# A change to a kernel

A Trainium2 kernel in Tile. Each change is traced through the code before it is run; then its result is given, and at the end why.

## The inputs

From the reference program:

~~~python
D_MODEL = 1024
BATCH = 1
SEQ = 1024
DEPTH = 2
DEC_BATCH = 8
DEC_SEQ = 1
PAST_LEN = 8192
PAGE_SIZE = 128
HEAD_DIM = 64
MIX_W = D_MODEL
GROUP_W = MIX_W // 4
N_NSA_HEADS = GROUP_W // HEAD_DIM
N_NSA_KV = 1
NSA_G = N_NSA_HEADS // N_NSA_KV
L_CMP = 32
L_SLC = 64
N_SEL = 16
WINDOW = 512
CMP_HID = 4 * HEAD_DIM
Q_BLOCK = 64
N_HG_HEADS = GROUP_W // HEAD_DIM
HG_DK = HEAD_DIM
HG_DV = HEAD_DIM
HG_CHUNK = 64
POOL_SIZES = (2, 4, 8, 16)
POOL_CH = GROUP_W // len(POOL_SIZES)
POOL_BUF = max(POOL_SIZES) - 1
N_MEM = 256
N_MEM_HEADS = 4
MEM_HD = GROUP_W // N_MEM_HEADS
ROPE_THETA = 10000.0
EPS = 1e-6
IN_WIDTHS = (N_NSA_HEADS * HEAD_DIM, 6 * N_NSA_KV * HEAD_DIM, 3 * N_NSA_HEADS,
             GROUP_W, GROUP_W, GROUP_W, GROUP_W, GROUP_W, MIX_W)
IN_W = sum(IN_WIDTHS)
kernel_name = 'hybrid_nsa_hgrn2_pool_memory_decode_step'
~~~

The reference program's inputs, by name, type and shape:

~~~text
x_prompt: float32 [1, 1024, 1024]
x_sample: float32 [8, 1, 1024]
mem_prompt: float32 [1, 256, 1024]
cache_nsa: float32 [2, 640, 128, 4, 1, 64]
cache_nsa_win: float32 [2, 8, 512, 2, 1, 64]
state_hgrn: float32 [2, 8, 4, 64, 64]
state_pool: float32 [2, 8, 15, 256]
cache_mem: float32 [2, 8, 256, 2, 4, 64]
page_table: int32 [8, 64]
norm_g: float32 [2, 1024]
w_in: float32 [2, 1024, 2956]
w_out: float32 [2, 1024, 1024]
nsa_qn: float32 [2, 64]
nsa_kn: float32 [2, 3, 64]
cmp_pe: float32 [2, 2, 32, 64]
cmp_w1: float32 [2, 2, 2048, 256]
cmp_w2: float32 [2, 2, 256, 64]
hg_lb: float32 [2, 256]
hg_on: float32 [2, 256]
pool_w: float32 [2, 4, 64, 64]
pool_scale: float32 [2, 256]
mem_norm: float32 [2, 1024]
w_mem_kv: float32 [2, 1024, 512]
mem_qn: float32 [2, 64]
mem_kn: float32 [2, 64]
~~~

## The kernel

This version passes the check below. Parts that the changes do not touch are left out, as marked.

~~~python
import math
import numpy as np
import concourse.bass as bass
import concourse.tile as tile
from concourse import mybir
from concourse.bass import ds
F32 = mybir.dt.float32
F32R = mybir.dt.float32r
BF = mybir.dt.bfloat16
I32 = mybir.dt.int32
U32 = mybir.dt.uint32
U8 = mybir.dt.uint8
# ... lines 13 to 16 left out
PSUM = bass.MemoryType.PSUM
# ... lines 18 to 33 left out
def _const_array():
    cols = {}
    parts = []
    at = 0
    def put(name, a):
# ... lines 39 to 43 left out
        parts.append(full)
# ... lines 45 to 72 left out
        same = (i[:, None] // (2 * lv)) == (i[None, :] // (2 * lv))
# ... lines 74 to 78 left out
class Lane:
    def __init__(self, pool, pre, alias=None, own=None, **tags):
        self.pool, self.pre, self.alias, self.own, self.tags = pool, pre, alias or {}, own or {}, tags
        self.at, self.use = {}, {}
    def __call__(self, tag):
        tag = self.alias.get(tag, tag)
        if tag == "h" and hasattr(self, "x"):
            return self.x("x")
        if tag in self.own:
            ps = self.own[tag][:self.use.get(tag)]
            self.at[tag] = self.at.get(tag, -1) + 1
            pool, cols, bufs = ps[self.at[tag] % len(ps)], 512, 1
        else:
            pool, (cols, bufs) = self.pool, self.tags[tag]
        return pool.tile([128, cols], F32, name=f"{self.pre}{tag}", tag=f"{self.pre}{tag}", bufs=bufs)
class Net:
# ... lines 95 to 137 left out
    def setup(self, ctx):
        tc, nc, a = self.tc, self.nc, self.a
        self.cp = ctx.enter_context(tc.tile_pool(name="const", bufs=1))
        self.dp = ctx.enter_context(tc.tile_pool(name="dram", bufs=1, space=DRAM))
        self.cst = self.cp.tile([128, NCONST], F32, name="cst")
        self.ident = self.c("ident")
        self.identr = self.cp.tile([128, 128], F32R, name="identr")
        self.mdiag = self.cp.tile([128, 128], F32R, name="mdiagr")
        self.mfar = self.cp.tile([128, 128], F32R, name="mfarr")
        self.lev = {lv: self.cp.tile([128, 128], U8, name=f"levm{lv}") for lv in LEVELS}
        self.half = self.cp.tile([128, 1], F32, name="half")
        nc.vector.memset(self.half, 0.5)
        self.ones = self.cp.tile([128, 128], F32, name="ones")
        nc.vector.memset(self.ones, 1.0)
        self.pts = self.cp.tile([1, NB * PAGES], I32, name="pts")
        self.idxc = self.cp.tile([128, L, NB * PAGES // 4], I32, name="idxc")
# ... lines 154 to 166 left out
        self.zero = self.cp.tile([128, 1], F32, name="zero")
# ... lines 168 to 197 left out
    def lane_pe(self, i0):
        return [i for i in self.nc.cur_bb.bb.instructions[i0:] if i.engine == ET.PE]
# ... lines 200 to 213 left out
        st = xp.tile([128, 4], F32, name="xst")
# ... lines 215 to 306 left out
        nc = self.nc
        w_in = self.a["w_in"][l]
        for n, m in enumerate(mts, 1 if self.steps else 0):
            c0, (kind, j) = self.MT[m]
            w = self.load_w(wp, w_in[:, c0:c0 + 128], 128, **kw)
            for c in range(3):
                ps = self.lane("x" if self.steps and 3 * n + c >= 9 and (3 * n + c) % 2 else "a")[:, :344]
                sl = slice(344 * c, 344 * c + 344)
                for k in range(KT):
                    with self.after(1.04 * (3 * n + c + k / 8 - 18) / 24):
                        self.mm3(ps, w[0][:, k], w[1][:, k], self.hTh[:, k, sl], self.hTl[:, k, sl], k == 0, k == KT - 1)
                fo = xp.tile([128, 344], F32, name="fo")
                if kind == "z":
                    th = xp.tile([128, 344], F32, name="fth")
                    nc.scalar.copy(fo, ps)
                    nc.scalar.activation(th, fo, AF.Tanh, scale=0.5)
                    nc.vector.scalar_tensor_tensor(fo, th, 1.0, fo, op0=OP.add, op1=OP.mult)
                else:
                    nc.scalar.copy(fo, ps)
                nc.sync.dma_start((self.zd if kind == "z" else self.hfd)[j][:, sl], fo)
    def headnorm(self, x, gain, pool, tag):
        nc = self.nc
        p, h = x.shape[0], x.shape[1]
        sq = pool.tile([128, h, 64], F32, name=f"{tag}sq")[:p]
        st = pool.tile([128, 3, h], F32, name=f"{tag}st")[:p]
        nc.vector.tensor_tensor(sq, x, x, op=OP.mult)
        nc.vector.tensor_reduce(st[:, 0], sq, axis=AX.X, op=OP.add)
        nc.vector.tensor_scalar(st[:, 1], st[:, 0], 1.0 / 64, EPS, op0=OP.mult, op1=OP.add)
        self.rsqrt(st[:, 2], st[:, 1], pool, f"{tag}rs")
        nc.vector.tensor_tensor(x, x, st[:, 2].unsqueeze(2).to_broadcast([p, h, 64]), op=OP.mult)
        if gain is not None:
            g = gain.unsqueeze(1).to_broadcast([p, h, 64]) if len(gain.shape) == 2 else gain
            nc.vector.tensor_tensor(x, x, g, op=OP.mult)
    def post_qkv(self, l, qkv, g, xp):
        nc, a = self.nc, self.a
        ts = slice(3 * g, 3 * g + 3)
        stq = xp.tile([128, 3, 7], F32, name="stq")
        st2 = xp.tile([128, 21], F32, name="st2")
        rsq = xp.tile([128, 21], F32, name="rsq")
        sq = xp.tile([128, 3, 4, 64], F32, name="sq", bufs=1)
        q4 = qkv[:, :, 0:256].rearrange("p t (h d) -> p t h d", d=64)
        k6 = qkv[:, :, 256:640].rearrange("p t (h two d) -> p t h two d", two=2, d=64)
        k3 = k6[:, :, :, 0]
        nc.vector.tensor_tensor(sq, q4, q4, op=OP.mult)
        nc.vector.tensor_reduce(stq[:, :, 0:4], sq, axis=AX.X, op=OP.add)
        nc.vector.tensor_tensor(sq[:, :, 0:3], k3, k3, op=OP.mult)
        nc.vector.tensor_reduce(stq[:, :, 4:7], sq[:, :, 0:3], axis=AX.X, op=OP.add)
        nc.vector.tensor_scalar(st2, stq.rearrange("p t h -> p (t h)"), 1.0 / 64, EPS, op0=OP.mult, op1=OP.add)
        self.rsqrt(rsq, st2, xp, "rsq")
        rv = rsq.rearrange("p (t h) -> p t h", h=7)
        for (x, h0, h, gain) in ((q4, 0, 4, self.qn), (k3, 4, 3, self.kn)):
            gb = gain.unsqueeze(1).to_broadcast([128, 3, h, 64])
            nc.vector.tensor_tensor(x, x, rv[:, :, h0:h0 + h].unsqueeze(3).to_broadcast([128, 3, h, 64]), op=OP.mult)
            nc.vector.tensor_tensor(x, x, gb, op=OP.mult)
            t1 = xp.tile([128, 3, 4, 32], F32, name="rp1", bufs=1)[:, :, :h]
            t2 = xp.tile([128, 3, 4, 32], F32, name="rp2", bufs=1)[:, :, :h]
            cs = self.cos[:, ts].unsqueeze(2).to_broadcast([128, 3, h, 32])
            sn = self.sin[:, ts].unsqueeze(2).to_broadcast([128, 3, h, 32])
            x1, x2 = x[:, :, :, 0:32], x[:, :, :, 32:64]
            t3 = xp.tile([128, 3, 4, 32], F32, name="rp3", bufs=1)[:, :, :h]
            nc.vector.tensor_tensor(t1, x1, cs, op=OP.mult)
            nc.vector.tensor_tensor(t2, x2, sn, op=OP.mult)
            nc.vector.tensor_tensor(t3, x2, cs, op=OP.mult)
            nc.vector.tensor_tensor(x2, x1, sn, op=OP.mult)
            nc.vector.tensor_tensor(x1, t1, t2, op=OP.subtract)
            nc.vector.tensor_tensor(x2, x2, t3, op=OP.add)
        for i in range(3 * g, 3 * g + 3):
            if i < NT:
                nc.sync.dma_start(a["o_nsa_p"][l, 0, i * 128:(i + 1) * 128].rearrange("t c o d -> t (c o d)"),
                                  qkv[:, i - 3 * g, 256:512])
                nc.sync.dma_start(self.kvd[i * 128:(i + 1) * 128], qkv[:, i - 3 * g, 256:384])
                if i >= 4:
                    nc.sync.dma_start(a["o_win_p"][l, 0, (i - 4) * 128:(i - 3) * 128].rearrange("t c o d -> t (c o d)"),
                                      qkv[:, i - 3 * g, 512:640])
            else:
                nc.sync.dma_start(a["o_nsa_s"][l, :, 0].rearrange("b c o d -> b (c o d)"), qkv[:NB, i - 3 * g, 256:512])
                nc.sync.dma_start(a["o_win_s"][l, :, WIN - 1].rearrange("b c o d -> b (c o d)"), qkv[:NB, i - 3 * g, 512:640])
            nc.sync.dma_start(self.qkvd[:, i], qkv[:, i - 3 * g, 0:640])
    def sm_unit(self, S, out, nm, sm):
        self.nc.scalar.activation(out, S, AF.Exp, bias=nm, accum_out=sm)
# ... lines 387 to 405 stand in the diff
        nc, a = self.nc, self.a
        pe = wp.tile([16, 2, 2, 64], F32, name="pe")
        peT = wp.tile([128, 2, 16], F32, name="peT")
        for t in range(2):
            for o in range(2):
                nc.sync.dma_start(pe[:, t, o], a["cmp_pe"][l, t].rearrange("(q two) d -> two q d", two=2)[o if t == 0 else 1 - o])
        ps = self.psT()
        for t in range(2):
            self.tr(ps[:, t * 16:t * 16 + 16], pe[:, t].rearrange("q o d -> q (o d)"))
        nc.vector.tensor_copy(peT.rearrange("p t q -> p (t q)"), ps[:, :32])
        return peT
    def cw2(self, l, xp, w2f):
        nc, a = self.nc, self.a
        w2 = xp.tile([128, 2, 2, 2, 64], F32R, name="w2", bufs=1)
        w2h, w2l = w2[:, :, :, 0], w2[:, :, :, 1]
        w2f = w2f.rearrange("p (t k d) -> p t k d", t=2, k=2)
        nc.sync.dma_start(w2f, a["cmp_w2"][l].rearrange("t (k p) d -> p t k d", p=128))
        self.split(w2h, w2l, w2f, 0.5)
        return w2
# ... lines 425 to 434 stand in the diff
                    nc.sync.dma_start(wf[o * 64:o * 64 + 64], src[o if t == 0 else 1 - o][:, 8 * c:8 * c + 8])
                for h in range(2):
                    hs = slice(4 * h, 4 * h + 4)
                    self.split(w1[t][c][0][:, hs], w1[t][c][1][:, hs], wf[:, hs], lo_eng=("dve", "pool")[c])
        w2 = self.cw2(l, cp["s"], cp["s"].tile([128, 256], F32, name="xs", bufs=2))
        return w1, None, w2, None, self.cbias
    def cload(self, l, u, g, xp, rb):
        nc, a = self.nc, self.a
        parts = []
        for h in range(2):
            n = 6 if h == 0 or u is None else 8
            R = xp.tile([128, 2, n, 64], F32, name=f"R{n}", tag=f"R{n}", bufs=rb if u is not None else 2)
            c1 = n // 2
            dst = R.rearrange("p a (t s) d -> p a t s d", s=c1)[:, :, :, 0:2].rearrange("p a t s d -> p a t (s d)")
            if n == 8:
                at = (u * 4 + g) * 2
                rows = a["cache_nsa"].rearrange("l p (t two) c o d -> (l p t) (two c o d)", two=2)
                for j in range(2):
                    nc.gpsimd.indirect_dma_start(R[:, j].rearrange("p c d -> p (c d)"), None, rows,
                                                 bass.IndirectOffsetOnAxis(ap=self.idxc[:, l, at + j:at + j + 1], axis=0))
            else:
                if u is not None:
                    at = u * 32 + g * 8
                    pages = []
                    for e, a0, an in ((ET.SP, 0, 2), (ET.Activation, 2, 2)):
                        _, p = nc.values_load_multi_w_load_instructions(
                            self.pts[0:1, at + a0:at + a0 + an], engines=[e], min_val=0, max_val=NPHYS - 1,
                            skip_runtime_bounds_check_because="page table entries index the cache's pages")
                        pages += p
                for j in range(4):
                    if u is not None:
                        src = a["cache_nsa"][l, ds(pages[j], 1), :, 0:2, 0, :].rearrange("o (p t) c d -> (o p) t (c d)", t=2)
                    else:
                        t0 = (4 * h + j) * 128
                        src = self.kvd[t0:t0 + 128].rearrange("(p t) d -> p t d", t=2)
                    (nc.scalar if j >= 2 else nc.sync).dma_start(dst[(j % 2) * 64:(j % 2) * 64 + 64, j // 2], src)
            Rs = R.rearrange("p a (t s) d -> p a t s d", s=3) if n == 6 else \
                R[:, :, 1:7].rearrange("p a (t s) d -> p a t s d", s=3)
            nc.vector.tensor_copy(Rs[:, :, :, 2], R[:, :, 0:2])
            parts += [(R[:, pr, c1 - 1:c1 + 1], R[:, pr, c1 + 1:c1 + 3]) for pr in range(2)]
# ... lines 475 to 488 stand in the diff
                pv = ps.rearrange("p (b r) -> p r b", r=16)
                hi = X[t][0][:, :, g * 32:g * 32 + 32]
                lo = X[t][1][:, :, g * 32:g * 32 + 32]
                nc.scalar.copy(hi, pv)
                nc.vector.tensor_tensor(lo, pv, hi.bitcast(F32), op=OP.subtract)
        return X
    def cmm(self, X, W, t):
        ps = self.lane("h")
        for q in range(16):
            w = W[0][t][q // 8]
            self.mm3(ps[:, :256], X[0][:, q], X[1][:, q], w[0][:, q % 8], w[1][:, q % 8], q == 0, q == 15)
        return ps
    def csilu(self, hid, n, bB, xp):
        nc = self.nc
        hh = xp.tile([128, 2, 2, 128], F32R, name="hh", bufs=1)
        hl = xp.tile([128, 2, 2, 128], F32R, name="hl", bufs=1)
        for t in range(2):
            xs = xp.tile([128, 256], F32, name="xs", bufs=2)
            th = xp.tile([128, 256], F32, name="xth", bufs=2)
            if bB is None:
                xs = hid[t][:32]
            else:
                nc.vector.tensor_tensor(xs[:n], hid[t][:n, :256], bB[:n, t], op=OP.add)
            nc.scalar.activation(th[:n], xs[:n], AF.Tanh, scale=0.5)
            nc.vector.scalar_tensor_tensor(xs[:n], th[:n], 1.0, xs[:n], op0=OP.add, op1=OP.mult)
            ps = self.psT()
            pv = ps[:, :256].rearrange("p (k b) -> p k b", k=2)[:, :, :n]
            for k in range(2):
                self.tr(pv[:, k], xs[:n, k * 128:k * 128 + 128])
            nc.scalar.copy(hh[:, t, :, :n], pv)
            nc.vector.tensor_tensor(hl[:, t, :, :n], pv, hh[:, t, :, :n].bitcast(F32), op=OP.subtract)
        return hh, hl
    def cout(self, hh, hl, n, W):
        w2 = W[2]
        w2h, w2l = w2[:, :, :, 0], w2[:, :, :, 1]
        pk = self.lane("h")
        for k in range(2):
            self.mm3(pk[:64, :n], w2h[:, 0, k], w2l[:, 0, k], hh[:, 0, k, :n], hl[:, 0, k, :n], k == 0, k == 1)
        mm = self.nc.tensor.matmul
        for k in range(2):
            mm(pk[:n, 128:256], hh[:, 1, k, :n], w2[:, 1, k].rearrange("p e d -> p (e d)"), start=k == 0, stop=k == 1)
            if k == 0:
                for j in range(2):
                    mm(pk[:n, 128:192], hl[:, 1, j, :n], w2h[:, 1, j], start=False, stop=False)
        return pk
    def ctail(self, l, u, hid, W, xp):
        nc = self.nc
        hh, hl = self.csilu(hid, 128, W[4], xp)
        pk = self.cout(hh, hl, 128, W)
        ko = xp.tile([64, 128], F32, name="ko")
        vo = xp.tile([128, 64], F32, name="vo")
        nc.scalar.copy(ko, pk[:64, :128])
        nc.scalar.copy(vo, pk[:, 192:256])
        nc.vector.tensor_tensor(vo, pk[:, 128:192], vo, op=OP.add)
        nc.sync.dma_start(self.kctd[l, u // 2][:, u % 2 * 128:u % 2 * 128 + 128], ko)
        nc.sync.dma_start(self.vcd[l, u], vo)
    def cprompt(self, l, wp, xp, other):
        nc, a = self.nc, self.a
        peT = self.cpe(l, wp)
        w2 = self.cw2(l, wp, wp.tile([128, 256], F32, name="w2f"))
        R = self.cload(l, None, 0, xp, 1)
        hid = []
        for t in range(2):
            X = xp.tile([128, 16, 33], F32, name="Xp")
            nc.vector.tensor_copy(X[:, :, 32], peT[:, t])
            ps = self.psT()
            for pr in range(4):
                self.tr(ps[:, pr * 128:pr * 128 + 128], R[pr][t].rearrange("p s d -> p (s d)"))
            nc.vector.tensor_tensor(X[:, :, :32], ps.rearrange("p (b r) -> p r b", r=16),
                                    peT[:, t].unsqueeze(2).to_broadcast([128, 16, 32]), op=OP.add)
            w1 = a["cmp_w1"][l, t].rearrange("(q two d) h -> two d q h", two=2, d=64)
            hp = self.lane("h")
            for c in range(4):
                wf = xp.tile([128, 4, 256], F32, name="pwf", bufs=3)
                for o in range(2):
                    nc.sync.dma_start(wf[o * 64:o * 64 + 64], w1[o if t == 0 else 1 - o][:, 4 * c:4 * c + 4])
                for q in range(4):
                    nc.tensor.matmul(hp[:33, :256], X[:, 4 * c + q], wf[:, q], start=c + q == 0, stop=c == 3 and q == 3)
                for _ in range([0, 2, 4, 6].count(4 * t + c)):
                    next(other, None)
            hs = xp.tile([33, 256], F32, name="phs")
            nc.vector.tensor_copy(hs, hp[:33, :256])
            hid.append(hs)
            pb = self.psT()
            nc.tensor.matmul(pb[:, :256], self.ones[32:33], hs[32:33], start=True, stop=True)
            nc.scalar.copy(self.cbias[:, t], pb[:, :256])
        hh, hl = self.csilu(hid, 32, None, xp)
        pk = self.cout(hh, hl, 32, (None, None, w2))
        nc.vector.tensor_copy(self.Kc.rearrange("p e s n -> p (e s n)"), self.zero.to_broadcast([128, 128]))
        for e in range(2):
            hs = slice(e * 64, e * 64 + 64)
            nc.scalar.copy(self.Kc[0:64, e, 0], pk[:64, :32])
            nc.scalar.copy(self.Kc[64:128, e, 0], pk[:64, :32])
            nc.vector.tensor_tensor(self.Kc[hs, e, 1], pk[:64, :32], self.Kc[0:64, e, 0].bitcast(F32), op=OP.subtract)
        vc = wp.tile([32, 64], F32, name="vcp")
        nc.scalar.copy(vc, pk[:32, 192:256])
        nc.vector.tensor_tensor(vc, pk[:32, 128:192], vc, op=OP.add)
        nc.vector.tensor_copy(self.VcP, self.zero.to_broadcast([128, 128]))
        nc.scalar.copy(self.VcP[:32, 0:64], vc)
        nc.vector.tensor_tensor(self.VcP[:32, 64:128], vc, self.VcP[:32, 0:64].bitcast(F32), op=OP.subtract)
# ... lines 589 to 609 left out
    def nsa_prep(self, i, KV, mcmp, wk):
# ... lines 611 to 637 left out
        cp = self.psT()[:, :256].rearrange("p (h s n) -> p h s n", s=2, n=32)
        for h in range(4):
            nc.tensor.matmul(cp[:, h], QS[:, h], self.Kc[:, h % 2].rearrange("p s n -> p (s n)"), start=True, stop=True)
        bc = [128, 4, 32]
        nc.vector.tensor_tensor(Pc, cp[:, :, 0], mcmp[:, i * 32:i * 32 + 32].unsqueeze(1).to_broadcast(bc), op=OP.add)
        nc.vector.tensor_tensor(Pc, cp[:, :, 1], Pc, op=OP.add)
        cm = wk.tile([128, 4], F32, name="cmx")
        nc.vector.tensor_reduce(cm, Pc, axis=AX.X, op=OP.max)
        nc.vector.tensor_tensor(Pc, Pc, cm.unsqueeze(2).to_broadcast(bc), op=OP.subtract)
        nc.scalar.activation(Pc, Pc, AF.Exp)
        nc.vector.tensor_reduce(cm, Pc, axis=AX.X, op=OP.add)
# ... lines 649 to 655 left out
    def nsa_unit(self, i, hp, QS, KV, Pc, wk, oT):
# ... lines 657 to 660 left out
        w0 = max(0, i - 4) * 128
        nw = nk - w0
        Pt = wk.tile([128, 2, 1664], F32, name="P")
        C = 1 if i < 4 else 2
        st = wk.tile([128, 4, 4, 2], F32, name="nst")
        nm, sm, ex, wg = [st[:, r, :, :C] for r in range(4)]
        chunks = []
        for e in range(2):
            h = 2 * hp + e
            for br in range(2):
                n = nw if br else nk
                c1 = n if C == 1 else (384 if br else 512)
                for c, (c0, m) in enumerate(((0, c1), (c1, n - c1))[:C]):
                    S = self.psS()[:, :m]
                    ks = slice(w0 * br + c0, w0 * br + c0 + m)
# ... lines 676 to 683 left out
                    nc.vector.tensor_reduce(one(nm), S, axis=AX.X, op=OP.max, negate=True)
                    p = Pt[:, e, 1024 * br + c0:1024 * br + c0 + m]
                    self.sm_unit(S, p, one(nm), one(sm))
                    chunks.append((p, one(wg)))
# ... lines 688 to 694 left out
        else:
            bc = tot.unsqueeze(2).to_broadcast([128, 4, 2])
            nc.vector.tensor_reduce(tot, nm, axis=AX.X, op=OP.min)
# ... lines 698 to 700 left out
            nc.vector.tensor_reduce(tot, sm, axis=AX.X, op=OP.add)
# ... lines 702 to 710 left out
        jobs = [(None, self.VcP)] + [(1024 + 128 * j, VS[:, w0 // 128 + j, 1]) for j in range(nw // 128)] \
# ... lines 712 to 714 left out
        for g in range(0, len(jobs), 2):
# ... lines 716 to 722 left out
            pl = wk.tile([128, 512], F32R, name="pl", bufs=2)
            n = 256 * len(pair)
            nc.scalar.copy(ph[:, :n], ps[:, :n])
            nc.vector.tensor_tensor(pl[:, :n], ps[:, :n], ph[:, :n].bitcast(F32), op=OP.subtract)
            for j, (_, V) in enumerate(pair):
                cs = slice(j * 256, j * 256 + 256)
                mm(O[:, :256], V, ph[:, cs], start=g + j == 0, stop=False)
                mm(O[:, :256], V, pl[:, cs], start=False, stop=g + j == last)
# ... lines 731 to 737 left out
    def sample_prep(self, l, pp, sp):
        nc, a = self.nc, self.a
        t = lambda name, shape, dt=F32: pp.tile(shape, dt, name=name)
        qT = self.s_qT = t("qT", [64, NB, 4])
        kTn = self.s_kTn = t("kTn", [64, 2, NB])
        self.s_R = t("R", [32, 64])
        nc.gpsimd.memset(self.s_R, 0.0)
        q = sp.tile([NB, 640], F32, name="qs")
        nc.sync.dma_start(q, self.qkvd[:NB, NT])
        ps = self.psT()
        for hp in range(2):
            self.tr(ps[:, hp * 8:hp * 8 + 8], q[:, hp * 128:hp * 128 + 128])
        self.tr(ps[:64, 16:24], q[:, 384:448])
        self.tr(ps[:64, 24:32], q[:, 512:576])
        qv = qT.rearrange("p b h -> p h b")
        pq = ps[:, 0:16].rearrange("p (hp b) -> p hp b", b=8)
        nc.vector.tensor_copy(qv[:, 0::2], pq[0:64])
        nc.vector.tensor_copy(qv[:, 1::2], pq[64:128])
        nc.vector.tensor_copy(kTn, ps[0:64, 16:32].rearrange("p (s b) -> p s b", b=8))
        nc.sync.dma_start(self.gtd, self.gates[:NB, NT].rearrange("p (h b) -> p h b", b=3))
        self.s_grp = {}
        for (b0, n) in ((0, 8),):
            nm = f"{b0}_{n}"
            r = 4 * n
            QM = t(f"QM{nm}", [128, n // 2, r])
            nc.gpsimd.memset(QM, 0.0)
            for e in range(2):
                x = QM[e * 64:e * 64 + 64]
                x = bass.AP(tensor=x.tensor, offset=x.offset + 4 * e, ap=[x.ap[0], [r + 8, n // 2], [1, 4]])
                nc.vector.tensor_copy(x, qT[:, b0 + e:b0 + n:2])
            QS = t(f"sQS{nm}", [128, n // 2, 32 + r], F32R)
            nc.vector.tensor_copy(QS[:, :, 0:r], QM)
            nc.vector.tensor_tensor(QS[:, :, 32:32 + r], QM, QS[:, :, 0:r].bitcast(F32), op=OP.subtract)
            gT = t(f"gT{nm}", [r, 3])
            nc.sync.dma_start(gT, self.gtd[b0:b0 + n].rearrange("b h r -> (b h) r"))
            vn = t(f"vn{nm}", [n, 2, 64])
            nc.sync.dma_start(vn, self.qkvd[b0:b0 + n, NT, 448:640].rearrange("b (a d) -> b a d", d=64)[:, 0::2])
            self.s_grp[(b0, n)] = QM, QS, gT, vn
    def s_softmax(self, S, P, br, sp):
        nc = self.nc
        st = sp.tile([32, 4], F32, name=f"sst{br}")[:S.shape[0]]
        nc.vector.tensor_reduce(st[:, 1:2], S, axis=AX.X, op=OP.max, negate=True)
# ... lines 780 to 783 left out
    def s_pv(self, P, ks, V, sc, sp, new=None):
# ... lines 785 to 788 left out
        at = 0
# ... lines 790 to 792 left out
        if new is not None:
# ... lines 794 to 809 left out
        nc.vector.tensor_reduce(x, t.rearrange("p b d -> p d b"), axis=AX.X, op=OP.add)
        pn = ps[:32, 448:512]
        nc.tensor.matmul(pn, self.c("sel32")[:n], x, start=True, stop=new is None)
        if new is not None:
            nc.tensor.matmul(pn, pnT, new, start=False, stop=True)
        nc.vector.scalar_tensor_tensor(self.s_R, pn, sc, self.s_R, op0=OP.mult, op1=OP.add)
    def s_tokens(self, K, V, ks, br, grp, sp):
# ... lines 817 to 828 left out
        for p in range(nb // 2):
            for S, (c0, m) in zip(Sg, cs):
                ln = sum(m)
                kh, kl = [sp.tile([128, 512], F32R, name=f"kt{x}", tag=f"kt{x}", bufs=2) for x in "hl"]
# ... lines 833 to 849 left out
        st = self.s_softmax(Ss, Ss, br, sp)
        nc.vector.tensor_tensor(st[:, 3:4], st[:, 3:4], gT[:, br:br + 1], op=OP.mult)
        self.s_pv(Ss, ks, V, st[:, 3:4], sp, vn[:, br - 1])
    def sample_window(self, l, sp):
        W = sp.tile([128, NB, 4, 128], F32, name="W")
        for b in range(NB):
            self.nc.sync.dma_start(W[:, b], self.a["cache_nsa_win"][l, b].rearrange("(c p) k o d -> p c (k o d)", p=128))
        self.s_tokens(lambda b, c, n: W.rearrange("p b c d -> p (b c d)")[:, (4 * b + c) * 128 - n:(4 * b + c) * 128 + 64], lambda c: W[:, :, c, 64:], [128] * 4, 2, (0, NB), sp)
    def sample_select(self, l, grp, sp):
# ... lines 859 to 867 left out
        for q, h in enumerate("hl"):
# ... lines 869 to 874 left out
        st = self.s_softmax(S[:r, :256], Pc, "c", sp)
# ... lines 876 to 879 left out
        nc.vector.tensor_reduce(imp, im[:nb, :256].rearrange("p (n two) -> p n two", two=2), axis=AX.X, op=OP.add)
# ... lines 881 to 902 left out
        for c in range(2):
# ... lines 904 to 908 left out
            nc.vector.tensor_reduce(hf[:, 2, cs], oh, axis=AX.X, op=OP.add)
# ... lines 910 to 969 left out
    def mem_attn(self, l, mp, wk):
# ... lines 971 to 975 left out
        for i in range(2):
# ... lines 977 to 983 left out
            for e in range(2):
                src = pk[e * 64:e * 64 + 64]
                own, oth = slice(e * 64, e * 64 + 64), slice(64 - e * 64, 128 - e * 64)
                nc.scalar.copy(MK[own, e::2, sl], src)
                nc.scalar.copy(MK[oth, e::2, sl], src)
                for hs in (own, oth):
                    nc.vector.tensor_tensor(ML[hs, e::2, sl], src, MK[own, e::2, sl].bitcast(F32), op=OP.subtract)
# ... lines 991 to 1015 left out
    def mem_unit(self, h, e, QM, MK, ML, MV, wk, oT):
# ... lines 1017 to 1025 left out
        st = wk.tile([128, 4, 2], F32, name="mst")
        nc.vector.tensor_reduce(st[:, 1], sv, axis=AX.X, op=OP.max, negate=True)
# ... lines 1028 to 1037 left out
        pl = wk.tile([128, 512], F32R, name="mpl", bufs=1)
        nc.scalar.copy(ph, ps)
        nc.vector.tensor_tensor(pl, ps, ph.bitcast(F32), op=OP.subtract)
        O = self.psA()
        for k in range(2):
            for x in (ph, pl):
                mm(O[:, :256], MV[:, k, h], x[:, k * 256:k * 256 + 256], start=k == 0 and x is ph, stop=k == 1 and x is pl)
# ... lines 1045 to 1047 left out
    def mem_sample(self, l, wk):
# ... lines 1049 to 1055 left out
        for b in range(NB):
# ... lines 1057 to 1060 left out
            nc.vector.tensor_reduce(ST[:, :, b], K.rearrange("p c (h d) -> p c h d", d=64), axis=AX.X, op=OP.add)
# ... lines 1062 to 1064 left out
        st = wk.tile([32, 4], F32, name="msst")
        P = wk.tile([32, 256], F32, name="msP")
        nc.vector.tensor_reduce(st[:, 1:2], S[:32, :256], axis=AX.X, op=OP.max, negate=True)
# ... lines 1068 to 1211 left out
    def hgrn_blocks(self, l, hp, b, t0_, q, k, G, G3, EGl, hv, S0, gB, wk):
# ... lines 1213 to 1237 left out
        for j in range(2):
            x = self.hst.pop(0)
            self.hst.append(x)
# ... lines 1241 to 1247 left out
            S.append(x)
# ... lines 1249 to 1304 left out
        st = wk.tile([128, 3, 4], F32, name="host")
        nc.gpsimd.tensor_tensor(sq, x, x, op=OP.mult)
        nc.vector.tensor_reduce(st[:, 0], sq, axis=AX.X, op=OP.add)
# ... lines 1308 to 1319 left out
    def pool_group(self, l, mp, mw):
# ... lines 1321 to 1330 left out
        for j in range(2):
            W = mw.tile([128, 128], F32, name="pw", tag="moT")
            nc.gpsimd.memset(W, 0.0)
            for e in range(2):
                nc.sync.dma_start(W[e * 64:e * 64 + 64, e * 64:e * 64 + 64], a["pool_w"][l, 2 * j + e])
# ... lines 1336 to 1376 left out
            for e in range(2):
                n = (2, 4, 8, 16)[2 * j + e] - 1
                hs = slice(e * 64, e * 64 + 64)
                nc.vector.tensor_reduce(ss[hs], sv[hs, :, 15 - n:15], axis=AX.X, op=OP.add)
            nc.vector.tensor_tensor(ss, ss, us, op=OP.add)
            nc.vector.scalar_tensor_tensor(ds_, ss, iw, us, op0=OP.mult, op1=OP.subtract)
            for c0, x in ((0, dl[:, 0:512]), (512, dl[:, 512:]), (T, ds_)):
                n = x.shape[1]
                pa = self.psA()
                mm(pa[:, :n], W, x, start=True, stop=True)
# ... lines 1387 to 1390 left out
    def ostart(self, l, wps, xp, yp, fp):
# ... lines 1392 to 1395 left out
        for k in range(KT):
            w = fp.tile([128, D], F32, name="wof", bufs=3)
            h, lo = [wps[k // 4].tile([128, D], F32R, name=f"wo{p}{k}") for p in "hl"]
            nc.sync.dma_start(w, wsrc[:, k])
            if k < 2:
                self.oy.append(self.oprep(l, k, xp, yp))
            self.split(h, lo, w, 0.5)
            self.wo[0].append(h)
            self.wo[1].append(lo)
    def oprep(self, l, i, xp, yp):
# ... lines 1406 to 1414 left out
        y = [yp.tile([128, KT, 128], F32R, name=f"oy{p}", bufs=2) for p in "hl"]
# ... lines 1416 to 1453 left out
    def stageO(self, l, xp, yp):
        nc, a = self.nc, self.a
        for i in range(NT):
# ... lines 1457 to 1463 left out
            if i + 2 < NT:
                at = self.tc.cur_priority
                self.prio(-0.5 + i / 100)
                self.oy.append(self.oprep(l, i + 2, xp, yp))
# ... lines 1468 to 1483 left out
        nc.sync.dma_start(self.kn.rearrange("p k d -> p (k d)"),
                          a["nsa_kn"][l:l + 1].rearrange("o k d -> o (k d)").to_broadcast([128, 192]))
    def run(self, stages="", layers=(0, 1)):
        from contextlib import ExitStack
        tc, nc, a = self.tc, self.nc, self.a
        pool = lambda st, name, bufs=1, **kw: st.enter_context(tc.tile_pool(name=name, bufs=bufs, reuse_waits="tile", **kw))
        bank = lambda st, name: pool(st, f"p{name}", space=PSUM)
        def begin(name):
            self.phase += 1
            self.prio(0)
        with ExitStack() as ctx:
            self.setup(ctx)
            for l in layers:
                lps, hps = ExitStack(), ExitStack()
                lp = pool(lps, f"lp{l}")
                hp = pool(hps, f"hT{l}")
                with ExitStack() as st:
                    begin(f"A{l}")
                    self.lane = Lane(bank(st, "a"), "a", t=(512, 2), a=(512, 4))
                    wp, xp = pool(st, "aw", 2), pool(st, "ax", 2)
                    with tc.tile_pool(name="an", bufs=2, reuse_waits="tile") as np_:
                        gB = np_.tile([128, D], F32, name="gB", bufs=1)
                        for i in range(NT + 1):
                            x = np_.tile([128, D], F32, name="x", bufs=2)
                            nc.sync.dma_start(x[:128 if i < NT else NB], self.xsrc(l, i))
                            if i == 0:
                                nc.sync.dma_start(gB, a["norm_g"][l:l + 1].to_broadcast([128, D]))
                                if l == 0:
                                    nc.sync.dma_start(self.cst, a["cst"][:, :NCONST])
                                self.alloc_hT(l, hp)
                            self.norm_tile(l, i, x, gB, np_)
                            if i == 1:
                                self.layer_params(l, lp)
                                if l:
                                    self.hgrn_par(l, lp)
                    if l == 0:
                        with tc.tile_pool(name="cst2", bufs=1, reuse_waits="tile") as tp:
                            self.late_setup(tp)
                    with tc.tile_pool(name="mk", bufs=1, reuse_waits="tile") as mp:
                        self.mTh = mp.tile([128, KT, 256], F32R, name="mTh")
                        self.mTl = mp.tile([128, KT, 256], F32R, name="mTl")
                        gB = xp.tile([128, D], F32, name="qkv")
                        nc.sync.dma_start(gB, a["mem_norm"][l:l + 1].to_broadcast([128, D]))
                        for i in range(2):
                            x = xp.tile([128, D], F32, name="qkv")
                            nc.sync.dma_start(x, a["mem_prompt"][0, i * 128:i * 128 + 128])
                            self.norm_T(x, 128, gB, xp, self.mTh, self.mTl, i * 128)
                        self.stageA1(l, wp, xp)
                        self.mem_kv(l, mp, wp, xp)
                        self.steps = []
                        self.prio(0.5)
                        ap = pool(st, "a2", side="right")
                        self.stageA2(l, range(1), ap, ap, cap=128, parts=4)
                with ExitStack() as st:
                    begin(f"P2{l}")
                    f = Lane(bank(st, "f"), "f", a=(512, 1), x=(512, 1))
                    m = Lane(bank(st, "m"), "m", s=(512, 2), t=(512, 3), a=(512, 1))
                    m.x = f
                    wp, xp = pool(st, "fw", 2), pool(st, "fx", 2)
                    self.lane = m
                    mp, mw, np_ = pool(st, "mem"), pool(st, "mw", 2), pool(st, "nsa", side="right")
                    self.prio(-0.5)
                    self.lane, self.steps = f, []
                    self.stageA2(l, range(1, 2), wp, xp, cap=128, parts=1, lo_eng="pool")
                    self.prio(0)
                    self.lane = m
                    i0 = len(nc.cur_bb.bb.instructions)
                    other = self.others(l, mp, mw)
                    with ExitStack() as s2:
                        self.cprompt(l, pool(s2, "cpw"), pool(s2, "cpx", 2), other)
                    nw = pool(st, "nw", 2, side="right")
                    self.nsa_prompt(l, np_, nw, other)
                    self.steps = self.lane_pe(i0)
                    self.prio(1.5)
                    self.lane = f
                    self.stageA2(l, range(2, 14), wp, xp, cap=128, parts=1)
                    for b in range(NB):
                        nc.sync.dma_start(a["o_win_s"][l, b, 0:WIN - 1].rearrange("w c o d -> w (c o d)"),
                                          a["cache_nsa_win"][l, b, 1:WIN].rearrange("w c o d -> w (c o d)"))
                hps.close()
# ... lines 1564 to 1583 stand in the diff
                        self.mem_sample(l, pool(s2, "ms", 2))
                    self.prio(1)
                    self.lane = c
                    for u in self.stageC(l, cp, 4):
                        c.use = dict(t=1) if u == 15 else {}
                with ExitStack() as st:
                    begin(f"O{l}")
                    mt = [bank(st, f"mt{j}") for j in range(2)]
                    o = Lane(bank(st, "o"), "o", a=(512, 2))
                    mt.append(bank(st, "mt2"))
                    m = Lane(bank(st, "m"), "m", own=dict(t=mt), a=(512, 1), s=(512, 2))
                    op = {k: pool(st, f"o{k}", 2 if k in "xy" else 1) for k in ('wA', 'f', 'y', 'wB', 'ss', 'x')}
                    self.prio(-0.5)
                    self.ostart(l, [op["wA"], op["wB"]], op["x"], op["y"], op["f"])
                    self.prio(1)
                    self.lane = o
                    self.stageO(l, op["x"], op["y"])
                    self.lane = m
                    self.prio(0)
                    self.sample_select(l, (0, NB), op["ss"])
                    self.sample_out(op["ss"])
                    self.prio(2)
                    self.oend(l, op["x"])
                lps.close()
_INS = ['x_prompt', 'x_sample', 'mem_prompt', 'cache_nsa', 'cache_nsa_win', 'state_hgrn', 'state_pool', 'cache_mem',
        'page_table', 'norm_g', 'w_in', 'w_out', 'nsa_qn', 'nsa_kn', 'cmp_pe', 'cmp_w1', 'cmp_w2', 'hg_lb', 'hg_on',
        'pool_w', 'pool_scale', 'mem_norm', 'w_mem_kv', 'mem_qn', 'mem_kn']
_OUTS = [('y_p', (1, T, D)), ('y_s', (NB, 1, D)), ('o_nsa_p', (L, 1, T, 4, 1, 64)), ('o_win_p', (L, 1, WIN, 2, 1, 64)),
         ('o_hgrn_p', (L, 1, 4, 64, 64)), ('o_pool_p', (L, 1, 15, 256)), ('o_mem_p', (L, 1, 256, 2, 4, 64)),
         ('o_nsa_s', (L, NB, 1, 4, 1, 64)), ('o_win_s', (L, NB, WIN, 2, 1, 64)), ('o_hgrn_s', (L, NB, 4, 64, 64)),
         ('o_pool_s', (L, NB, 15, 256))]
def kernel(**inputs):
    import concourse.bacc as bacc
    from concourse.bass_utils import run_bass_kernel_spmd
    nc = bacc.Bacc("TRN2", target_bir_lowering=False, num_devices=1)
    arrays, aps = {}, {}
    given = {n: np.ascontiguousarray(np.asarray(inputs[n])) for n in _INS}
    given["cst"] = CONST
    for name, x in given.items():
        arrays[f"in_{name}_dram"] = x
        aps[name] = nc.dram_tensor(f"in_{name}_dram", x.shape, mybir.dt.from_np(x.dtype), kind="ExternalInput").ap()
    for i, (name, shape) in enumerate(_OUTS):
        aps[name] = nc.dram_tensor(f"out_{i}_dram", shape, F32, kind="ExternalOutput").ap()
    with tile.TileContext(nc, schedule_with_timeline_sim=True) as tc:
        Net(tc, nc, aps).run()
    r = run_bass_kernel_spmd(nc, [arrays], core_ids=[0])
    return tuple(r.results[0][f"out_{i}_dram"] for i in range(len(_OUTS)))
~~~

## The check

Each version is built for the chip and then run in the instruction-level simulator with its race detector on. The run must end, and the outputs must be finite and agree with the reference within bounds. A version can fail by a data race, a semaphore race, a deadlock, NaN or inf, wrong values, a read of memory that it has not written, or a refusal by the build. The simulator fills memory that was never written with NaN and refuses most reads of bytes that still belong to an earlier tile. Tile gives a tile its slot at its first write; tiles of one tag take their slots in the order in which the code first writes them, while other ready work may be reordered; a deadlock over slots is found when the kernel is built.

## Change 1, to the kernel above

~~~diff
--- before.py
+++ after.py
@@ -387,19 +387,19 @@
     def stageC(self, l, cp, rb):
         nc = self.nc
         xp, self.cxp, self.cxn = cp["s"], [cp[f"X{n}"] for n in range(3)], 0
+        W = self.cweights(l, cp)
         R = [self.cload(l, 0, g, cp["R"], rb) for g in range(4)]
-        W = self.cweights(l, cp)
         X = self.ctrans(R)
         hid = None
         for u in range(16):
             yield u
             R = [self.cload(l, u + 1, g, cp["R"], rb) for g in range(4)] if u < 15 else None
-            new = [self.cmm(X[0], W, 0)]
+            new = [None, self.cmm(X[1], W, 1)]
             if u:
                 self.ctail(l, u - 1, hid, W, xp)
             if R:
                 nx = self.ctrans(R)
-            new.append(self.cmm(X[1], W, 1))
+            new[0] = self.cmm(X[0], W, 0)
             hid, X = new, nx
         self.ctail(l, 15, hid, W, xp)
     def cpe(self, l, wp):
@@ -425,10 +425,10 @@
     def cweights(self, l, cp):
         nc, a = self.nc, self.a
         w1 = [[[cp[f"w{t}"].tile([128, 8, 256], F32R, name=f"w1{p}{t}{c}") for p in "hl"] for c in range(2)] for t in range(2)]
-        for t in range(2):
+        for t in (1, 0):
             src = a["cmp_w1"][l, t].rearrange("(q two d) h -> two d q h", two=2, d=64)
             for c in range(2):
-                x = 2
+                x = 2 - t
                 tag = f"X{'hl'[c]}{x}"
                 wf = cp[f"X{x}"].tile([128, 8, 256], F32, name=f"st{tag}", tag=tag, bufs=1)
                 for o in range(2):
@@ -475,14 +475,14 @@
         return parts
     def ctrans(self, Rs):
         nc = self.nc
-        X = []
-        for t in range(2):
+        X = [None, None]
+        for t in (1, 0):
             n = self.cxn % 3
             self.cxn += 1
             pool = self.cxp[n]
-            X.append([pool.tile([128, 16, 128], F32R, name=f"X{p}{n}", bufs=1) for p in "hl"])
+            X[t] = [pool.tile([128, 16, 128], F32R, name=f"X{p}{n}", bufs=1) for p in "hl"]
         for g, R in enumerate(Rs):
-            for t in range(2):
+            for t in (1, 0):
                 ps = self.psT()
                 for pr in range(4):
                     self.tr(ps[:, pr * 128:pr * 128 + 128], R[pr][t].rearrange("p s d -> p (s d)"))
@@ -1564,20 +1564,19 @@
                 ns = pool(lps, "ns", side="right")
                 with ExitStack() as st:
                     begin(f"P3{l}")
-                    bk = [bank(st, f"c{n}") for n in range(5)]
-                    c = Lane(None, "c", {"a": "h"}, own=dict(t=[bk[0], bk[1], bk[3]], h=[bk[2], bk[4]]))
-                    c.use = dict(t=2, h=1)
-                    m = Lane(bank(st, "m"), "m", {"s": "a"}, t=(512, 2), a=(512, 1))
-                    cp = {n: pool(st, f"c{n}", 2 if n == "s" else 1) for n in ('w0', 'R', 'X2', 'w1', 'X0', 'X1', 's')}
+                    bk = [bank(st, f"c{n}") for n in range(8)]
+                    m = Lane(None, "m", {"s": "a"}, own=dict(t=[bk[0], bk[2]], a=[bk[1]]))
+                    m.use = dict(t=1)
+                    c = Lane(None, "c", {"a": "h"}, own=dict(t=[bk[3], bk[4], bk[6]], h=[bk[5], bk[7]]))
+                    cp = {n: pool(st, f"c{n}", 2 if n == "s" else 1, side="right") for n in ('w0', 'X2', 'X1', 's', 'w1', 'X0', 'R')}
                     self.lane = m
                     self.prio(0)
-                    i0 = len(nc.cur_bb.bb.instructions)
-                    with ExitStack() as s2:
-                        self.sample_prep(l, ns, pool(s2, "pl"))
                     with ExitStack() as s2:
                         self.hgrn_gates(l, pool(s2, "hp"))
                     with ExitStack() as s2:
                         self.hgrn(l, pool(s2, "hg"), pool(s2, "hw", 2))
+                    with ExitStack() as s2:
+                        self.sample_prep(l, ns, pool(s2, "pl"))
                     with ExitStack() as s2:
                         self.sample_window(l, pool(s2, "sw"))
                     with ExitStack() as s2:
~~~

### Trace

1. The hunks in order.
- `stageC`: `cweights` moves ahead of the first four `cload` calls; `cmm` for t=1 is issued first, `cmm` for t=0 after `ctrans`. Touches lane tag "h", `new`, `hid`.
- `cweights`: t runs (1, 0); staging tile `wf` uses x = 2 - t, so tags Xh1/Xl1 for t=1 and Xh2/Xl2 for t=0.
- `ctrans`: X tiles are created and filled in order t=1, t=0; rotation `cxn % 3`.
- `run`, P3: eight one-bank PSUM pools; lane m owns bk0, bk2 (t) and bk1 (a, s) with `m.use = dict(t=1)`; lane c owns bk3, bk4, bk6 (t) and bk5, bk7 (h); the initial `c.use = dict(t=2, h=1)` is removed; `cp` pools move to `side="right"` in a new order; `i0` is removed; `sample_prep` moves behind `hgrn`.

2. Bank count. Before: five pools plus m with 2 + 1 = 8. After: eight pools of `[128, 512]` F32, 2 KiB per partition each. The Trainium skill, page "PSUM — Partial Sum Buffer", gives 8 banks of 2 KiB. P2's pools are closed by their `ExitStack`, so the total fits.

3. Is the X rotation still free of cycles? First `ctrans`: t=1 takes pool 0, t=0 pool 1, `cxn` = 2. Trip u=0: `cmm(X[1])` reads pool 0; `ctrans` gives t=1 pool 2, t=0 pool 0; `cmm(X[0])` reads pool 1. Trip u=1: `cmm(X[1])` reads pool 2; `ctrans` takes pool 1 (read at the end of u=0) and pool 0 for t=0?

4. Correction by counting. u=0 consumes `cxn` 2, 3 (pools 2, 0); u=1 consumes 4, 5 (pools 1, 2). So in u=1, t=1 takes pool 1, released by the last `cmm` of u=0, and t=0 takes pool 2, released by the first `cmm` of u=1; the live X[0] in pool 0 is untouched. u=2 takes 0, 1; live X[0] sits in pool 2. u=14 consumes 30, 31 (pools 0, 1), with live X[0] in pool 29 % 3 = 2. At u=15 `R` is None and no tile is made. Every reused slot has its reader written earlier in the code.

5. Staging tiles. t=1 stages in pool X1 under tags Xh1, Xl1: `[128, 8, 256]` F32 is 8192 bytes, equal to `[128, 16, 128]` F32R. The first `ctrans` tile of the same tag (name `Xh1`, default tag) is X[0], written after `self.split(w1[t][c][0][:, hs], ...)` has read `wf`. The splits need only `wf` and the `w1` tiles, so that wait resolves. t=0 stages in X2, first reused at u=0. `W[0][t]` is still indexed by t, and `src[o if t == 0 else 1 - o]` follows t, so values are unchanged. Moving `cweights` ahead of `cload` touches separate tags.

6. The "h" lane. `ps = self.own[tag][:self.use.get(tag)]`, then `self.at[tag] + 1` selects `ps[at % len(ps)]`; each pool has one slot (`bufs` = 1, tag "ch"). `c.use = dict(t=1) if u == 15 else {}` runs at each yield, before any `cmm`, so h always rotates over two banks, both before and after the change. `c` has no attribute `x`, so the redirect is not taken. Sequence after the change, A = bk5, B = bk7:
- at 0: `cmm` t=1, u=0, bank A (hid1 of block 0).
- at 1: `cmm` t=0, u=0, bank B (hid0 of block 0).
- at 2: `cmm` t=1, u=1, bank A. It must wait for the release of hid1(0).
- `ctail(0)`: `csilu` reads hid0 (B) then hid1 (A); `cout` takes at 3, bank B, released by the read of hid0.
- at 4: `cmm` t=0, u=1, bank A, which holds hid1(1).

7. Who releases hid1(1)? Only `nc.vector.tensor_tensor(xs[:n], hid[t][:n, :256], bB[:n, t], op=OP.add)` with t=1 in `ctail(1)`. Compare the passing code: at 0 hid0(0) A, at 1 hid1(0) B, at 2 hid0(1) A, at 3 pk B, at 4 hid1(1) A over hid0(1). There the holder is hid0, read first in `csilu` at t=0, and the waiter is hid1, read second: `csilu` order agrees with slot order. After the change the holder is hid1(1) and the waiter is hid0(1), while `csilu` still runs `for t in range(2)`.

8. Can the t=1 read overtake the t=0 read? Other ready work may be reordered, but `xs = xp.tile([128, 256], F32, name="xs", bufs=2)` is one tag, and the reads of hid are the first writes of the `xs` tiles. Tiles of one tag are first written in code order, so `xs` for t=0 in `ctail(1)` is written before `xs` for t=1. The second buffer does not lift that order. The chain:
- `xs`(t=0, block 1) reads hid0(1), needing the `cmm` at 4.
- The `cmm` at 4 needs bank A, held by hid1(1).
- hid1(1) is released after `xs`(t=1, block 1) is first written.
- `xs`(t=1) comes after `xs`(t=0).
This is a cycle over slots, independent of timing. `W[4]` is `self.cbias`, not None, so the `else` branch with these writes is the one taken.

9. Does block 0 escape? hid1(0) and hid0(0) sit in different banks, so `ctail(0)` can finish. Block 1 shares A. For u=2: at 5 hid1(2) B, at 6 pk of `ctail(1)` A, at 7 hid0(2) B, the same conflict on B. With three allocations per trip over two banks, both hid tiles of every block from 1 on land in one bank.

10. The "t" lane of c. The first `ctrans` now rotates over three banks instead of two; each `ps` is read by the copy and subtract straight after its transposes. That only adds room.

11. Lane m. With `m.use = dict(t=1)` only bk0 serves "t" unless a later line alters it. `sample_prep` takes one `self.psT()` and reads it in three copies, which closes. The bodies of `hgrn`, `hgrn_gates`, `s_tokens` and `mem_sample` are largely left out, so whether two live "t" tiles are needed is not decided here.

12. Moved and removed names. `sample_prep` reads `self.qkvd[:NB, NT]`, written in `post_qkv` in phase A; its products are used by `sample_window` and later, still after it. Whether `hgrn` uses them is left out. `i0` has no printed use in the rest of P3 and stays defined from P2. The SBUF total after the move to the right side cannot be formed; tile sizes are unchanged.

13. Weighing. Steps 6 to 9 give a slot cycle between tag "ch" on bk5 and tag "xs", certain on every schedule from block 1 of layer 0. A space refusal from the new pool sides, or a second cycle on the single m bank, is possible but not shown. The forecast is a deadlock found at build.

Verdict before the run: it deadlocks (chance of passing: 10 in 100).

### Result

The version deadlocked.

~~~text
DeadlockException: Deadlock detected!
Tile ch_9079 (needed by I-9080, InstMatmult from kernel.py::100) is waiting for a slot of tag 'ch' (without tag= or offset=, a tile's tag is its name) of pool 'pc5' (bufs=1); all of that tag's slots are held by ch_8930.
Tile R6_9422 (needed by I-9435, InstDMACopy from kernel.py::470) is waiting for a slot of tag 'R6' (without tag= or offset=, a tile's tag is its name) of pool 'cR' (bufs=4); all of that tag's slots are held by R6_9128, R6_9152, R6_9176, R6_9200.
Tile R8_9438 (needed by I-9441, InstDMACopy from kernel.py::453) is waiting for a slot of tag 'R8' (without tag= or offset=, a tile's tag is its name) of pool 'cR' (bufs=4); all of that tag's slots are held by R8_9144, R8_9168, R8_9192, R8_9216.
Tile ct_9338 (needed by I-9339, InstMatmult from kernel.py::205) is waiting for a slot of tag 'ct' (without tag= or offset=, a tile's tag is its name) of pool 'pc4' (bufs=1); all of that tag's slots are held by ct_9317.
Tile ch_9373 (needed by I-9374, InstMatmult from kernel.py::100) is waiting for a slot of tag 'ch' (without tag= or offset=, a tile's tag is its name) of pool 'pc7' (bufs=1); all of that tag's slots are held by ch_9224.
Tile Xh0_9313 (needed by I-9322, InstTensorCopy from kernel.py::492) is waiting for a slot of tag 'Xh0' (without tag= or offset=, a tile's tag is its name) of pool 'cX0' (bufs=1); all of that tag's slots are held by Xh0_8727.
If the tiles on a line above must be live at the same time, raise bufs= for their tag or give some of them another tag.
  line 1626, in kernel: with tile.TileContext(nc, schedule_with_timeline_sim=True) as tc:
~~~

## Trying a fix

Steps 7 to 9 found it: `ch_9079` is the t=0 product of block 1, `ch_8930` its t=1 product on `pc5`; `ch_9373` and `ch_9224` repeat this on `pc7`. The repair can make `csilu` read t=1 first, keeping the change's product order.

~~~diff
--- before.py
+++ after.py
@@ -503,5 +503,5 @@
         hh = xp.tile([128, 2, 2, 128], F32R, name="hh", bufs=1)
         hl = xp.tile([128, 2, 2, 128], F32R, name="hl", bufs=1)
-        for t in range(2):
+        for t in (1, 0):
             xs = xp.tile([128, 256], F32, name="xs", bufs=2)
             th = xp.tile([128, 256], F32, name="xth", bufs=2)
~~~

The first `xs` write of block 1 now reads its t=1 product and frees bank A for the t=0 product, which the second `xs` write reads. The `Xh0`, `ct`, `R6` and `R8` waits then resolve in turn. `cprompt` also calls `csilu`, but both of its `hid` tiles are ready in separate slots. The single m bank for "t" stays a risk, though the message names no m tile, so a pass is likely. Chance of passing: 82 in 100.

The patched version passed the check.

The run confirms the cause and that lane m, as the change sets it, has enough "t" banks, which is one bank unless a left-out line alters `m.use`; the patched version was not run on a chip. The patch cures the fault: the bank's holder is now read before its waiter. It gives up no part of the change. Another place is the lane: `bk[2]`, idle under `m.use = dict(t=1)` if no left-out line alters that, could be a third h bank, which was not run.

## Why change 1 failed

The deciding rule is Tile's: tiles of one tag are first written in code order, so the two `xs` adds of a block cannot change places, whatever the number of buffers.

Before the change `csilu` was the same, but the tile that held the bank was hid0, which it reads first.

No kernel is built.

On a chip. The build stops while the instructions are being ordered, so no program exists and nothing reaches a chip.

The trace in hindsight. Steps 6 to 9 decided it, by the real cause, and the run of the patched version bears them out.

Step 3 is false in "pool 0 for t=0": `cxn` 5 gives pool 2, as step 4 corrected.

Steps 11 and 12 rested on left-out lines. The patched version settles their doubts for the check: lane m has enough "t" banks, the pools fit on `side="right"`, and `sample_prep` passes in its new place. The message does not name the layer.

To carry over. When the order of two producers whose tiles rotate through the same slots is swapped, number the allocations to find which tiles share a slot. Then check that the consumer, whose tiles of one tag are first written in code order, reads the holder before the waiter.
